# A change to a kernel

A Trainium2 kernel in Tile for eight cores. Each change is traced through the code before it is run; then its result is given, and at the end why.

## The inputs

From the reference program:

~~~python
D_MODEL = 1024
BATCH = 1
SEQ = 256
DEPTH = 2
N_MIXERS = 2
N_HEADS = 16
HEAD_DIM = D_MODEL // N_HEADS
MOBA_BLOCK = 256
MOBA_TOPK = 3
Q_CHUNK = 32
ROPE_THETA = 10000.0
CONV_WIDTH = 3
D_FF = 2816
RMS_EPS = 1e-6
NEG_INF = -1e30
N_CONV_LAYERS = (DEPTH + 1) // 2
N_ATTN_LAYERS = DEPTH // 2
kernel_name = "hybrid_shortconv_moba_convffn"
_drawn_inputs = setup_float32
def setup_float32(seed: int = 0) -> dict:
    key = jax.random.key(0)
    ks = jax.random.split(key, 16)
    D = D_MODEL
    f32 = jnp.float32
    def nrm(k, shape, scale):
        return jax.random.normal(k, shape, dtype=f32) * scale
    return {
        "x": nrm(ks[0], (BATCH, SEQ, D), 1.0),
        "mix_norm": 1.0 + nrm(ks[1], (DEPTH, D), 0.02),
        "sc_w_in": nrm(ks[2], (N_CONV_LAYERS, D, 3 * D), D ** -0.5),
        "sc_w_conv": nrm(ks[3], (N_CONV_LAYERS, CONV_WIDTH, D), CONV_WIDTH ** -0.5),
        "sc_w_out": nrm(ks[4], (N_CONV_LAYERS, D, D), D ** -0.5),
        "moba_w_qkv": nrm(ks[5], (N_ATTN_LAYERS, D, 3 * D), D ** -0.5),
        "moba_w_o": nrm(ks[6], (N_ATTN_LAYERS, D, D), D ** -0.5),
        "ffn_norm": 1.0 + nrm(ks[7], (DEPTH, D), 0.02),
        "ffn_w_up": nrm(ks[8], (DEPTH, D, 2 * D_FF), D ** -0.5),
        "ffn_w_conv": nrm(ks[9], (DEPTH, CONV_WIDTH, 2 * D_FF), CONV_WIDTH ** -0.5),
        "ffn_w_down": nrm(ks[10], (DEPTH, D_FF, D), D_FF ** -0.5),
        "final_norm": 1.0 + nrm(ks[11], (D,), 0.02),
    }
def setup_float32(seed=0):
    import zlib
    import numpy as np
    out = dict(_drawn_inputs(seed))
    spreads = {}
    factors = {'ffn_norm': 3.469, 'final_norm': 2.827}
    for name, (base, spread) in spreads.items():
        noise = np.random.default_rng([zlib.crc32(name.encode()), seed]).standard_normal(out[name].shape)
        drawn = base * np.exp(spread * noise) if base else spread * noise
        out[name] = __import__('jax').numpy.asarray(drawn.astype(out[name].dtype))
    for name, factor in factors.items():
        out[name] = (out[name] * factor).astype(out[name].dtype)
    return out
def setup_inputs():
    return {k: jnp.asarray(v).astype(jnp.bfloat16) for k, v in setup_float32(0).items()}
~~~

## The kernel

This version passes the check below.

~~~python
from contextlib import ExitStack
import numpy as np
import ml_dtypes
import concourse.bass as bass
from concourse import mybir
BF = mybir.dt.bfloat16
F32 = mybir.dt.float32
ACT = mybir.ActivationFunctionType
ALU = mybir.AluOpType
AX = mybir.AxisListType
ENG = mybir.EngineType
D = 1024
S = 256
T = 128
FF = 2816
FO = FF // 8
EPS = 1e-6
ALL8 = ("core_a", "core_b", "hbm")
KT = (128, 128, 96)
def input_shard_spec():
    return {
        "sc_w_out": (None, None, ALL8),
        "sc_w_conv": (None, None, ALL8),
        "ffn_norm": (None, ALL8),
        "moba_w_o": (None, None, ALL8),
        "ffn_w_down": (None, ALL8, None),
    }
def _consts():
    p = np.arange(128)
    mask = np.where(p[None, :] <= p[:, None], 0.0, -1e30).astype(np.float32)
    perm = np.zeros((128, 128), np.float32)
    for i in range(128):
        if (i % 64) < 32:
            perm[i + 32, i] = -1.0
        else:
            perm[i - 32, i] = 1.0
    blk = (p[:, None] % 16 == p[None, :] % 16).astype(np.float32)
    inv = (np.float32(10000.0) ** (-np.arange(32, dtype=np.float32) / np.float32(32))).astype(np.float32)
    ang = np.arange(S, dtype=np.float32)[:, None] * inv[None, :]
    cos = np.cos(ang).astype(np.float32).T[p % 32]
    sin = np.sin(ang).astype(np.float32).T[p % 32]
    return np.concatenate([mask, perm, blk, cos, sin], axis=1).astype(ml_dtypes.bfloat16)
def kernel(tc, ins, outs):
    nc = tc.nc
    pe, ve, sc, gp, sp = nc.tensor, nc.vector, nc.scalar, nc.gpsimd, nc.sync
    out = outs[0]
    cb_d = nc.inline_tensor(_consts(), name="cb_const")
    pid = nc.partition_id()
    with ExitStack() as es:
        wp = es.enter_context(tc.sbuf_pool(name="wp", bufs=1))
        ap = es.enter_context(tc.sbuf_pool(name="ap", bufs=2))
        psP = es.enter_context(tc.psum_pool(name="psP", bufs=5))
        psM = es.enter_context(tc.psum_pool(name="psM", bufs=2))
        psW = es.enter_context(tc.psum_pool(name="psW", bufs=1))
        def W(shape, dt, name):
            return wp.tile(shape, dt, name=name)
        def PS(shape, dt=F32):
            return psP.tile(shape, dt, name="psP")
        def PM(shape, dt=F32):
            return psM.tile(shape, dt, name="psM")
        idt = W([128, 128], BF, "idt")
        ident = idt[:]
        cb = W([128, 896], BF, "cb")
        maskb, perm, cf = cb[:, 0:128], cb[:, 128:256], cb[:, 384:896]
        warm_w = W([128, 512], BF, "warm_w")
        blkf = W([128, 128], F32, "blkf")
        x_sb = W([128, 2, D], BF, "x_sb")
        w_in = [W([128, 8, 128], BF, f"w_in{b}") for b in range(3)]
        w_out = W([128, 8, 128], BF, "w_out")
        w_qkv = [W([128, 8, 128], BF, f"w_qkv{b}") for b in range(3)]
        w_o = W([128, 8, 128], BF, "w_o")
        w_up = [[[W([128, 4, FO], BF, f"w_up{l}{g}{k}") for k in range(2)] for g in range(2)] for l in range(2)]
        w_dn = [[W([128, D], BF, f"w_dn{l}{i}") for i in range(3)] for l in range(2)]
        st0 = W([8, 128], BF, "st0")
        stg = W([3, 128], BF, "stg")
        stc3 = W([3, 128], BF, "stc3")
        stc = W([12, FO], BF, "stc")
        g0T = W([128, 8], F32, "g0T")
        wT = W([128, 6], F32, "wT")
        wC = W([128, 3, 12], F32, "wC")
        gfin = W([128, 128], BF, "gfin")
        dg_sc = W([128, 3, 128], BF, "dg_sc")
        dg = [W([128, 3, 6, 128], BF, f"dg{l}") for l in range(2)]
        onesf = W([128, 128], F32, "onesf")
        onesb = W([128, 128], BF, "onesb")
        expo = W([128, 1], F32, "expo")
        cvb = W([128, 2 + S], BF, "cvb")
        hb = [[W([128, 2, 2 + S], BF, f"hb{l}_{i}") for i in range(3)] for l in range(2)]
        kT = W([128, S], BF, "kT")
        vsb = [W([128, 128], BF, f"vsb{h}") for h in range(2)]
        def G2(shape, dt, name):
            return [W(shape, dt, f"{name}_{h}") for h in range(2)]
        y_s, ev_y = G2([128, T], BF, "y_s"), G2([128, 8, T], BF, "ev_y")
        xg_s = [G2([128, T], BF, f"xg_s{i}") for i in range(3)]
        ev_x = [G2([128, 8, T], BF, f"ev_x{i}") for i in range(3)]
        ss_s = [G2([1, T], F32, f"ss_s{i}") for i in range(3)]
        ev_ss = [G2([8, T], F32, f"ev_ss{i}") for i in range(3)]
        xhi = [G2([128, T], BF, f"xhi{i}") for i in range(3)]
        xlo = [G2([128, T], BF, f"xlo{i}") for i in range(2)]
        ev_x3 = G2([128, 8, 16], BF, "ev_x3")
        p0_s, ev_p0 = G2([128, 8, T], BF, "p0_s"), G2([128, 8, T], BF, "ev_p0")
        o_s, ev_o = G2([128, T], BF, "o_s"), G2([128, 8, T], BF, "ev_o")
        p1_s, ev_p1 = G2([128, D], BF, "p1_s"), G2([128, 8, 128], BF, "ev_p1")
        f_s, ev_f = G2([128, 128], BF, "f_s"), G2([128, D], BF, "ev_f")
        def dep(inst, on):
            tc.add_manual_dep(
                inst.ins, on.ins.name,
                mybir.DependencyInfo(mybir.DependencyClass.Sync, mybir.DependencyReason.DATA), reason="load window",
            )
        def colw(name, l, off, n):
            return ins[name][l, :, bass.ds(pid * n + off, n)].rearrange("(r p) n -> p r n", p=128)
        def first_loads():
            sc.dma_start(out=x_sb[:, 0, :], in_=ins["x"][0, 0:128, :])
            sc.dma_start(out=x_sb[:, 1, :], in_=ins["x"][0, 128:256, :])
            sc.dma_start(out=st0[:], in_=ins["mix_norm"][0, :].rearrange("(r p) -> r p", p=128))
            sc.preload_act_table_set("exp_and_others")
            sp.dma_start(out=w_in[2][:], in_=colw("sc_w_in", 0, 2 * D, 128))
            sp.dma_start(out=stg[2:3, :], in_=ins["mix_norm"][1:2, bass.ds(pid * 128, 128)])
            sp.dma_start(
                out=stc[:],
                in_=ins["ffn_w_conv"].rearrange("l j (g c) -> (l j) g c", g=2)[:, :, bass.ds(pid * FO, FO)],
            )
            for b in (1, 0):
                sp.dma_start(out=w_in[b][:], in_=colw("sc_w_in", 0, b * D, 128))
            sp.dma_start(out=stg[0:2, :], in_=ins["ffn_norm"][:, :])
            sp.dma_start(out=w_out[:], in_=ins["sc_w_out"][0, :, :].rearrange("(p r) n -> p r n", p=128))
        def load_up_piece(l, j, gate):
            g, k = j // 2, j % 2
            d = sp.dma_start(
                out=w_up[l][g][k][:],
                in_=ins["ffn_w_up"][l, 512 * k : 512 * k + 512, bass.ds(pid * FO + g * FF, FO)].rearrange(
                    "(r p) n -> p r n", p=128
                ),
            )
            if gate is not None:
                dep(d, gate)
        def load_dn(l, gate):
            for i in range(3):
                d = sp.dma_start(
                    out=w_dn[l][i][0 : KT[i], :], in_=ins["ffn_w_down"][l, 128 * i : 128 * i + KT[i], :]
                )
                if gate is not None:
                    dep(d, gate)
        def load_qkv(b, gate):
            dep(sp.dma_start(out=w_qkv[b][:], in_=colw("moba_w_qkv", 0, b * D, 128)), gate)
        def load_consts(gate):
            dep(sp.dma_start(out=cb[:], in_=cb_d[:, :]), gate)
        def load_wo(gate):
            dep(sp.dma_start(out=w_o[:], in_=ins["moba_w_o"][0, :, :].rearrange("(p r) n -> p r n", p=128)), gate)
        def load_gfin(gate):
            d = sp.dma_start(
                out=gfin[:],
                in_=ins["final_norm"].rearrange("(q d) -> q d", q=8).unsqueeze(1).broadcast_to([8, 16, 128]),
            )
            dep(d, gate)
        groups = [list(range(8))]
        shared = [t for lst in (ev_y, *ev_x, *ev_ss, ev_x3, ev_p0, ev_o, ev_p1, ev_f) for t in lst]
        cc = es.enter_context(
            tc.collective(replica_groups=groups, shared_outs=[t[:] for t in shared], sems=24)
        )
        slot = iter(range(24))
        def send(dst, src, **kw):
            sem = cc.sems[next(slot)]
            inc = cc.remote_dma_broadcast_einops(dst[:], src, remote_sem=sem, **kw)
            cc.wait_inc(sem, inc, acquire=[dst[:]])
        AG = "R p f -> S p R f"
        AGP = dict(repeat="R (a r) f -> S (R a) r f", sizes={"a": 16, "r": 8})
        ve.memset(warm_w[:], 0.0)
        ve.memset(onesf[:], 1.0)
        ve.memset(onesb[:], 1.0)
        ve.memset(expo[:], -0.5)
        ve.memset(cvb[:, 0:2], 0.0)
        for l in range(2):
            for i in range(3):
                ve.memset(hb[l][i][:, :, 0:2], 0.0)
        def rsq(src, dst, scale=1.0 / D):
            v = ap.tile([128, 1], F32, name="vtmp")
            ve.tensor_scalar(v[:], src, scale, EPS, ALU.mult, ALU.add)
            gp.tensor_tensor(dst, v[:], expo[:], ALU.pow)
        def diag_of(dst, src, pat, m=128):
            gp.affine_select(
                out=dst, in_=src, pattern=pat, compare_op=ALU.is_equal, fill=0.0, base=0, channel_multiplier=-1
            )
        pw = psW.tile([128, 512], F32, name="psW")
        def warm(n):
            for _ in range(n):
                pe.matmul(pw[:], warm_w[:, 0:128], warm_w[:], start=True, stop=True)
        def setup_g0():
            ps = PM([128, 8], BF)
            pe.transpose(ps[:], st0[:], idt[0:8, 0:8])
            ve.tensor_copy(g0T[:], ps[:])
        def setup_gains():
            ps = PM([128, 3], BF)
            pe.transpose(ps[:], stg[:], idt[0:3, 0:3])
            ve.tensor_copy(wT[:, 3:6], ps[:])
        def setup_wc():
            ps = PM([128, 3], BF)
            pe.transpose(ps[:], stc3[:], idt[0:3, 0:3])
            ve.tensor_copy(wT[:, 0:3], ps[:])
        def setup_dgsc():
            diag_of(dg_sc[:], wT[:, 0:3].unsqueeze(2).broadcast_to([128, 3, 128]), [[0, 3], [1, 128]])
        def setup_conv():
            ps = PM([128, 3, 12], BF)
            for i in range(3):
                n = KT[i]
                pe.transpose(ps[0:n, i, :], stc[:, 128 * i : 128 * i + n], idt[0:12, 0:12])
            ve.tensor_copy(wC[:, 0:2, :], ps[:, 0:2, :])
            ve.tensor_copy(wC[0:96, 2, :], ps[0:96, 2, :])
        def setup_diag(l, i):
            n = KT[i]
            diag_of(
                dg[l][0:n, i, :, :], wC[0:n, i, 6 * l : 6 * l + 6].unsqueeze(2).broadcast_to([n, 6, 128]),
                [[0, 6], [1, 128]],
            )
        class Mix:
            def __init__(self, h):
                self.h = h
                self.p = {}
            def sq(self):
                sq = ap.tile([128, D], BF, name="sq")
                self.ss = ap.tile([128, 1], F32, name="ss")
                sc.activation(sq[:], x_sb[:, self.h, :], ACT.Square, accum_out=self.ss[:])
            def pow(self):
                r = ap.tile([128, 1], F32, name="r0")
                rsq(self.ss[:], r[:])
                self.dr = ap.tile([128, 128], BF, name="diagr")
                diag_of(self.dr[:], r[:].broadcast_to([128, 128]), [[1, 128]])
            def rr(self):
                pb = PM([128, 128])
                pe.matmul(pb[:], onesb[:], self.dr[:], start=True, stop=True)
                self.rb = ap.tile([128, 128], F32, name="rb0")
                self.rb2 = ap.tile([128, 128], F32, name="rb2")
                sc.activation(self.rb2[:], pb[:], ACT.Square)
                sc.copy(self.rb[:], pb[:])
            def tr_(self, q):
                if q == 0:
                    self.hT = ap.tile([128, 8, 128], BF, name="hT")
                    self.pt = []
                ps = PS([128, 4, 128], BF)
                for k in range(4):
                    kk = 4 * q + k
                    pe.transpose(ps[:, k, :], x_sb[:, self.h, 128 * kk : 128 * kk + 128], ident)
                self.pt.append(ps)
            def ev(self, q):
                gb = g0T[:, 4 * q : 4 * q + 4].unsqueeze(2).broadcast_to([128, 4, 128])
                ve.tensor_tensor(self.hT[:, 4 * q : 4 * q + 4, :], self.pt[q][:], gb, ALU.mult)
            def mm(self, b):
                self.p[b] = ps = PS([128, 128])
                for k in range(8):
                    pe.matmul(ps[:], w_in[b][:, k, :], self.hT[:, k, :], start=(k == 0), stop=(k == 7))
            def cv(self):
                vv = ap.tile([128, 128], F32, name="vv")
                ve.tensor_tensor(vv[:], self.p[2][:], self.rb2[:], ALU.mult)
                c0 = 2 + T * self.h
                ve.tensor_tensor(cvb[:, c0 : c0 + T], self.p[1][:], vv[:], ALU.mult)
            def conv(self):
                h = self.h
                self.pc = PS([128, 128])
                for j in range(3):
                    pe.matmul(
                        self.pc[:], dg_sc[:, j, :], cvb[:, T * h + j : T * h + j + T], start=(j == 0), stop=(j == 2)
                    )
                self.cr = ap.tile([128, 128], F32, name="cr")
                ve.tensor_tensor(self.cr[:], self.pc[:], self.rb[:], ALU.mult)
            def y(self):
                h = self.h
                i = ve.tensor_tensor(y_s[h][:], self.p[0][:], self.cr[:], ALU.mult)
                send(ev_y[h], y_s[h][:], **AGP)
                return i
        GAIN = (3, 5, 4)
        def emit_x(i, h, ps):
            g = wT[:, GAIN[i] : GAIN[i] + 1]
            inst = ve.tensor_scalar(xg_s[i][h][:], ps[:], g, 0.0, ALU.mult, ALU.add)
            send(ev_x[i][h], xg_s[i][h][:], repeat=AG)
            sq = ap.tile([128, T], BF, name="sqx")
            sc.activation(sq[:], ps[:], ACT.Square)
            return inst, sq, ps
        def ss_x(i, h, st):
            _, sq, ps = st
            pr = PM([1, T])
            pe.matmul(pr[:], onesb[:, 0:1], sq[:], start=True, stop=True)
            inst = sc.copy(ss_s[i][h][:], pr[:])
            send(ev_ss[i][h], ss_s[i][h][:], repeat="R p f -> S (R p) f")
            sc.copy(xhi[i][h][:], ps[:])
            if i < 2:
                ve.tensor_tensor(xlo[i][h][:], ps[:], xhi[i][h][:], ALU.subtract)
            return inst
        def add_res(ps, i, h):
            pe.matmul(ps[:], ident, xhi[i][h][:], start=True, stop=False)
            pe.matmul(ps[:], ident, xlo[i][h][:], start=False, stop=False)
        def r_col(i, h):
            pc = PM([128, 1])
            pe.matmul(pc[:], ev_ss[i][h][:], onesf[0:8, 0:1], start=True, stop=True)
            r = ap.tile([128, 1], F32, name="rcol")
            rsq(pc[:], r[:])
            dr = ap.tile([128, 128], BF, name="diagr")
            diag_of(dr[:], r[:].broadcast_to([128, 128]), [[1, 128]])
            return r, dr
        def r_row(dr):
            pb = PM([128, 128])
            pe.matmul(pb[:], onesb[:], dr[:], start=True, stop=True)
            rb = ap.tile([128, 128], F32, name="rbc")
            sc.copy(rb[:], pb[:])
            return rb
        def s2(h):
            ps = PS([128, T])
            pe.matmul(ps[:], x_sb[:, h, bass.ds(pid * 128, 128)], ident, start=True, stop=False)
            for k in range(8):
                pe.matmul(ps[:], w_out[:, k, :], ev_y[h][:, k, :], start=False, stop=(k == 7))
            return emit_x(0, h, ps)
        class Ffn:
            def __init__(self, l, h, dn):
                self.l, self.h, self.ev = l, h, ev_x[0 if l == 0 else 2][h]
                self.xi = 0 if l == 0 else 2
                self.ps, self.acts, self.pc = {}, [], {}
            def up(self, i, gu):
                n = KT[i]
                if gu == 0:
                    self.ps[i] = PS([128, 2, T])
                ps = self.ps[i]
                for k in range(8):
                    last = pe.matmul(
                        ps[0:n, gu, :], w_up[self.l][gu][k // 4][:, k % 4, 128 * i : 128 * i + n], self.ev[:, k, :],
                        start=(k == 0), stop=(k == 7),
                    )
                return last
            def rc(self):
                self.r, self.dr = r_col(self.xi, self.h)
            def rr(self):
                self.rb = r_row(self.dr)
            def evac(self, i):
                n = KT[i]
                c0 = 2 + T * self.h
                ve.tensor_tensor(
                    hb[self.l][i][0:n, :, c0 : c0 + T], self.ps[i][0:n, :, :],
                    self.rb[0:n, :].unsqueeze(1).broadcast_to([n, 2, T]), ALU.mult,
                )
            def conv(self, i):
                n, h, l = KT[i], self.h, self.l
                pc = PS([128, 2, T])
                for gu in range(2):
                    for j in range(3):
                        pe.matmul(
                            pc[0:n, gu, :], dg[l][0:n, i, 2 * j + gu, 0:n],
                            hb[l][i][0:n, gu, T * h + j : T * h + j + T],
                            start=(j == 0), stop=(j == 2),
                        )
                self.pc[i] = pc
            def gates(self):
                ths, sgs = [], []
                for i in range(3):
                    n, pc = KT[i], self.pc[i]
                    th = ap.tile([128, T], F32, name=f"th{i}")
                    sc.activation(th[0:n, :], pc[0:n, 0, :], ACT.Tanh, scale=0.5)
                    ths.append(th)
                def sg_(i):
                    n, pc = KT[i], self.pc[i]
                    sg = ap.tile([128, T], F32, name=f"sg{i}")
                    ve.scalar_tensor_tensor(sg[0:n, :], ths[i][0:n, :], 1.0, pc[0:n, 0, :], ALU.add, ALU.mult)
                    sgs.append(sg)
                def a_(i):
                    n, pc = KT[i], self.pc[i]
                    a = ap.tile([128, T], BF, name=f"act{i}")
                    ve.scalar_tensor_tensor(a[0:n, :], sgs[i][0:n, :], 0.5, pc[0:n, 1, :], ALU.mult, ALU.mult)
                    self.acts.append(a)
                sg_(0), sg_(1), a_(0), sg_(2), a_(1), a_(2)
            def down(self, q):
                pd = PS([128, 256])
                h = self.h
                if self.l == 0:
                    for m in range(2):
                        for i in range(3):
                            n, c = KT[i], 128 * (2 * q + m)
                            pe.matmul(
                                pd[:, 128 * m : 128 * m + 128], w_dn[0][i][0:n, c : c + 128],
                                self.acts[i][0:n, :], start=(i == 0), stop=(i == 2),
                            )
                else:
                    for i in range(3):
                        n = KT[i]
                        pe.matmul(
                            pd[:], self.acts[i][0:n, :], w_dn[1][i][0:n, 256 * q : 256 * q + 256],
                            start=(i == 0), stop=(i == 2),
                        )
                dst = p0_s[h][:].rearrange("p s t -> p (s t)") if self.l == 0 else p1_s[h][:]
                dst = dst[:, 256 * q : 256 * q + 256]
                last = sc.copy(dst, pd[:]) if q % 2 else ve.tensor_copy(dst, pd[:])
                if q == 3:
                    if self.l == 0:
                        send(ev_p0[h], p0_s[h][:], rearrange="R p S t -> S p R t")
                    else:
                        send(ev_p1[h], p1_s[h][:], rearrange="R (S a) (q d) -> S (q a) R d", sizes={"a": 16, "q": 8})
                return last
        def s4(h):
            ps = PS([128, T])
            add_res(ps, 0, h)
            for k in range(8):
                pe.matmul(ps[:], ident, ev_p0[h][:, k, :], start=False, stop=(k == 7))
            return emit_x(1, h, ps)
        class Attn:
            def __init__(self, h):
                self.h, self.ev = h, ev_x[1][h]
            def qk(self, b):
                p = PS([128, T])
                if b == 0:
                    self.pq = [p]
                else:
                    self.pq.append(p)
                for k in range(8):
                    pe.matmul(p[:], w_qkv[b][:, k, :], self.ev[:, k, :], start=(k == 0), stop=(k == 7))
            def cs(self, b):
                h = self.h
                if b == 0:
                    self.t1 = ap.tile([128, 2, T], BF, name="t1")
                    self.t2 = ap.tile([128, 2, T], BF, name="t2")
                for t, o in ((self.t1, 0), (self.t2, S)):
                    ve.tensor_tensor(t[:, b, :], self.pq[b][:], cf[:, o + T * h : o + T * h + T], ALU.mult)
            def v(self):
                self.pv = PS([128, 128])
                for k in range(8):
                    pe.matmul(self.pv[:], self.ev[:, k, :], w_qkv[2][:, k, :], start=(k == 0), stop=(k == 7))
            def rc(self):
                self.r, self.dr = r_col(1, self.h)
                self.r8 = ap.tile([128, 1], F32, name="r8")
                ve.tensor_scalar(self.r8[:], self.r[:], 0.125, 0.0, ALU.mult, ALU.add)
            def rr(self):
                self.rb = r_row(self.dr)
            def rope(self, b):
                pr = PS([128, T])
                pe.matmul(pr[:], ident, self.t1[:, b, :], start=True, stop=False)
                pe.matmul(pr[:], perm, self.t2[:, b, :], start=False, stop=True)
                if b == 0:
                    self.qT = ap.tile([128, T], BF, name="qT")
                    sc.copy(self.qT[:], pr[:])
                else:
                    self.pr = pr
            def kv(self):
                h = self.h
                ve.tensor_tensor(kT[:, T * h : T * h + T], self.pr[:], self.rb[:], ALU.mult)
            def vs(self):
                sc.activation(vsb[self.h][:], self.pv[:], ACT.Copy, scale=self.r[:])
            def scores(self):
                h = self.h
                nk = T * (h + 1)
                mx = ap.tile([128, 2], F32, name="mx")
                nm = ap.tile([128, 2], F32, name="nm")
                l = ap.tile([128, 2], F32, name="lsum")
                rl = ap.tile([128, 2], F32, name="rl")
                self.P = P = ap.tile([128, 2, S], BF, name="P")
                ss = [PS([128, S]) for _ in range(2)]
                for e in range(2):
                    pe.matmul(
                        ss[e][:, 0:nk], self.qT[64 * e : 64 * e + 64, :], kT[64 * e : 64 * e + 64, 0:nk],
                        start=True, stop=False,
                    )
                    pe.matmul(ss[e][:, T * h : T * h + T], ident, maskb, start=False, stop=True)
                for e in range(2):
                    ve.reduce_max(mx[:, e : e + 1], ss[e][:, 0:nk], axis=AX.X)
                    ve.tensor_scalar(nm[:, e : e + 1], mx[:, e : e + 1], self.r8[:], -1.0, ALU.mult, ALU.mult)
                    sc.activation(
                        P[:, e, 0:nk], ss[e][:, 0:nk], ACT.Exp, bias=nm[:, e : e + 1], scale=self.r8[:],
                        accum_out=l[:, e : e + 1],
                    )
                for e in range(2):
                    ve.reciprocal(rl[:, e : e + 1], l[:, e : e + 1])
                    ve.tensor_scalar(P[:, e, 0:nk], P[:, e, 0:nk], rl[:, e : e + 1], 0.0, ALU.mult, ALU.add)
            def tr(self, e):
                h = self.h
                if e == 0:
                    self.PT = ap.tile([128, 2, 2, 128], BF, name="PT")
                pt = PS([128, 2, 128], BF)
                for kb in range(h + 1):
                    pe.transpose(pt[:, kb, :], self.P[:, e, 128 * kb : 128 * kb + 128], ident)
                (sc.copy if e else ve.tensor_copy)(self.PT[:, e, 0 : h + 1, :], pt[:, 0 : h + 1, :])
            def pv_(self):
                h = self.h
                po = PS([128, 128])
                for e in range(2):
                    for kb in range(h + 1):
                        pe.matmul(
                            po[64 * e : 64 * e + 64, :], vsb[kb][:, 64 * e : 64 * e + 64], self.PT[:, e, kb, :],
                            start=(kb == 0), stop=(kb == h),
                        )
                last = ve.tensor_copy(o_s[h][:], po[:])
                send(ev_o[h], o_s[h][:], **AGP)
                return last
        def s6(h):
            ps = PS([128, T])
            add_res(ps, 1, h)
            for k in range(8):
                pe.matmul(ps[:], w_o[:, k, :], ev_o[h][:, k, :], start=False, stop=(k == 7))
            return emit_x(2, h, ps)
        def s6b(h, st):
            inst = ss_x(2, h, st)
            send(ev_x3[h], xhi[2][h][:].rearrange("p (s a) -> p s a", a=16), rearrange="R p S a -> S p R a")
            return inst
        class Fin:
            def __init__(self, h):
                self.h = h
            def sum(self):
                h = self.h
                self.ps = ps = PS([128, 128])
                pe.matmul(ps[:], ev_x3[h][:].rearrange("p q a -> p (q a)"), ident, start=True, stop=False)
                for k in range(8):
                    pe.matmul(ps[:], ident, ev_p1[h][:, k, :], start=False, stop=(k == 7))
                sq = ap.tile([128, 128], F32, name="sqf")
                self.ss = ap.tile([128, 1], F32, name="ssf")
                sc.activation(sq[:], ps[:], ACT.Square, accum_out=self.ss[:])
            def fin(self):
                h = self.h
                pc = PM([128, 1])
                pe.matmul(pc[:], blkf[:], self.ss[:], start=True, stop=True)
                r = ap.tile([128, 1], F32, name="rfin")
                rsq(pc[:], r[:])
                ve.scalar_tensor_tensor(f_s[h][:], self.ps[:], r[:], gfin[:], ALU.mult, ALU.mult)
                send(ev_f[h], f_s[h][:], repeat="R (q a) d -> S (R a) (q d)", sizes={"a": 16, "q": 8})
                sp.dma_start(out=out[0, T * h : T * h + T, :], in_=ev_f[h][:])
        with tc.manual_schedule(engines={ENG.PE, ENG.Activation, ENG.DVE, ENG.Pool, ENG.SP}):
            first_loads()
            diag_of(ident, onesf[:], [[1, 128]])
            load_up_piece(0, 0, None)
            warm(5)
            A, B = Mix(0), Mix(1)
            A.sq()
            sc.dma_start(out=stc3[:], in_=ins["sc_w_conv"][0, :, :])
            A.tr_(0), A.tr_(1)
            setup_g0()
            A.pow()
            A.ev(0), A.ev(1)
            warm(1)
            B.sq()
            B.tr_(0), B.tr_(1)
            B.ev(0)
            B.pow()
            B.ev(1)
            warm(1)
            A.rr()
            A.mm(2)
            setup_wc()
            setup_dgsc()
            setup_conv()
            A.mm(1)
            B.mm(2)
            A.cv()
            setup_diag(0, 0)
            setup_diag(0, 1)
            B.rr()
            A.conv()
            A.mm(0)
            yA = A.y()
            setup_gains()
            setup_diag(0, 2)
            setup_diag(1, 0)
            for j in range(1, 3):
                load_up_piece(0, j, yA)
            B.mm(1)
            B.cv()
            B.conv()
            B.mm(0)
            warm(2)
            a = s2(0)
            load_up_piece(0, 3, a[0])
            ss_x(0, 0, a)
            yB = B.y()
            load_dn(0, yB)
            setup_diag(1, 1)
            warm(3)
            A, B = Ffn(0, 0, None), Ffn(0, 1, None)
            A.up(0, 0), A.up(1, 0), A.up(2, 0)
            A.rc()
            b = s2(1)
            A.up(0, 1)
            A.rr()
            ssb = ss_x(0, 1, b)
            for i in range(3):
                load_qkv(i, ssb)
            setup_diag(1, 2)
            A.evac(0)
            A.up(1, 1)
            A.up(2, 1)
            A.evac(1), A.evac(2)
            for i in range(3):
                A.conv(i)
            A.gates()
            B.up(0, 0), B.up(1, 0), B.up(2, 0)
            B.rc()
            for q in range(4):
                e = A.down(q)
            load_consts(e), load_wo(e)
            B.up(0, 1), B.rr(), B.up(1, 1)
            B.evac(0), B.evac(1)
            B.up(2, 1)
            B.evac(2)
            a = s4(0)
            sa = ss_x(1, 0, a)
            for j in range(4):
                load_up_piece(1, j, sa)
            for i in range(3):
                B.conv(i)
            B.gates()
            C, D_ = Attn(0), Attn(1)
            C.qk(0)
            C.rc()
            C.cs(0)
            C.qk(1)
            C.cs(1)
            B.down(0), B.down(1)
            C.rope(0)
            C.rope(1)
            C.rr()
            C.kv()
            C.v()
            C.vs()
            C.scores()
            B.down(2), B.down(3)
            ve.tensor_copy(blkf[:], cb[:, 256:384])
            C.tr(0)
            C.tr(1)
            C.pv_()
            b = s4(1)
            ss_x(1, 1, b)
            warm(1)
            a = s6(0)
            sa = s6b(0, a)
            load_dn(1, sa)
            load_gfin(sa)
            D_.qk(0)
            D_.cs(0)
            D_.rc()
            D_.qk(1)
            D_.cs(1)
            D_.v()
            D_.rope(0)
            D_.rope(1)
            D_.rr()
            D_.kv()
            D_.vs()
            D_.scores()
            FA, FB = Fin(0), Fin(1)
            A, B = Ffn(1, 0, None), Ffn(1, 1, None)
            A.up(0, 0), A.up(1, 0)
            A.rc()
            D_.tr(0)
            A.up(2, 0)
            D_.tr(1)
            A.rr()
            D_.pv_()
            A.up(0, 1)
            A.evac(0)
            A.up(1, 1)
            A.evac(1)
            A.up(2, 1)
            A.evac(2)
            for i in range(3):
                A.conv(i)
            A.gates()
            b = s6(1)
            for q in range(4):
                A.down(q)
            s6b(1, b)
            B.up(0, 0), B.up(1, 0)
            B.rc()
            B.up(2, 0)
            FA.sum()
            B.rr()
            B.up(0, 1)
            FA.fin()
            B.evac(0)
            B.up(1, 1), B.up(2, 1)
            B.evac(1), B.evac(2)
            for i in range(3):
                B.conv(i)
            B.gates()
            for q in range(4):
                B.down(q)
            FB.sum()
            FB.fin()
~~~

## The check

Each version is built for the chip and then run in the instruction-level simulator with its race detector on. The run must end, and the outputs must be finite and agree with the reference within bounds. A version can fail by a data race, a semaphore race, a deadlock, NaN or inf, wrong values, a read of memory that it has not written, or a refusal by the build. The simulator fills memory that was never written with NaN and refuses most reads of bytes that still belong to an earlier tile. Tile gives a tile its slot at its first write; tiles of one tag take their slots in the order in which the code first writes them, while other ready work may be reordered; a deadlock over slots is found when the kernel is built. The race detector takes semaphore waits and drains, with what follows from them, as order. Queue order serves between TensorE's matmuls and transposes, except in the row-tile case below; on another engine it does not order a compute instruction's write after an earlier compute instruction's read, whatever the distance. It also counts as data races, when nothing orders them, two engines on one PSUM bank and 32-partition quadrant, reads included; two matmuls from different row tiles of one tiling mode into one bank and quadrant; and two Pool instructions in which different Q7 cores both read or both write the same 16 partitions, the cores being counted from each operand's start partition. A wait on an engine's compute instruction covers its earlier compute instructions. Most reads of SBUF or PSUM bytes last written under another tensor's name are refused, padding included.

## Change 1, to the kernel above

~~~diff
--- before.py
+++ after.py
@@ -49,15 +49,14 @@
     with ExitStack() as es:
         wp = es.enter_context(tc.sbuf_pool(name="wp", bufs=1))
         ap = es.enter_context(tc.sbuf_pool(name="ap", bufs=2))
-        psP = es.enter_context(tc.psum_pool(name="psP", bufs=5))
-        psM = es.enter_context(tc.psum_pool(name="psM", bufs=2))
-        psW = es.enter_context(tc.psum_pool(name="psW", bufs=1))
+        psP = es.enter_context(tc.psum_pool(name="psP", bufs=4))
+        psU = es.enter_context(tc.psum_pool(name="psU", bufs=4))
         def W(shape, dt, name):
             return wp.tile(shape, dt, name=name)
         def PS(shape, dt=F32):
             return psP.tile(shape, dt, name="psP")
-        def PM(shape, dt=F32):
-            return psM.tile(shape, dt, name="psM")
+        def PU(shape, dt=F32):
+            return psU.tile(shape, dt, name="psU")
         idt = W([128, 128], BF, "idt")
         ident = idt[:]
         cb = W([128, 896], BF, "cb")
@@ -98,7 +97,7 @@
         xhi = [G2([128, T], BF, f"xhi{i}") for i in range(3)]
         xlo = [G2([128, T], BF, f"xlo{i}") for i in range(2)]
         ev_x3 = G2([128, 8, 16], BF, "ev_x3")
-        p0_s, ev_p0 = G2([128, 8, T], BF, "p0_s"), G2([128, 8, T], BF, "ev_p0")
+        p0_s, ev_p0 = G2([128, D], BF, "p0_s"), G2([128, 8, T], BF, "ev_p0")
         o_s, ev_o = G2([128, T], BF, "o_s"), G2([128, 8, T], BF, "ev_o")
         p1_s, ev_p1 = G2([128, D], BF, "p1_s"), G2([128, 8, 128], BF, "ev_p1")
         f_s, ev_f = G2([128, 128], BF, "f_s"), G2([128, D], BF, "ev_f")
@@ -181,26 +180,26 @@
             gp.affine_select(
                 out=dst, in_=src, pattern=pat, compare_op=ALU.is_equal, fill=0.0, base=0, channel_multiplier=-1
             )
-        pw = psW.tile([128, 512], F32, name="psW")
-        def warm(n):
+        def warm(n, alloc=PS):
+            pw = alloc([128, 512])
             for _ in range(n):
                 pe.matmul(pw[:], warm_w[:, 0:128], warm_w[:], start=True, stop=True)
         def setup_g0():
-            ps = PM([128, 8], BF)
+            ps = PS([128, 8], BF)
             pe.transpose(ps[:], st0[:], idt[0:8, 0:8])
             ve.tensor_copy(g0T[:], ps[:])
         def setup_gains():
-            ps = PM([128, 3], BF)
+            ps = PS([128, 3], BF)
             pe.transpose(ps[:], stg[:], idt[0:3, 0:3])
             ve.tensor_copy(wT[:, 3:6], ps[:])
         def setup_wc():
-            ps = PM([128, 3], BF)
+            ps = PS([128, 3], BF)
             pe.transpose(ps[:], stc3[:], idt[0:3, 0:3])
             ve.tensor_copy(wT[:, 0:3], ps[:])
         def setup_dgsc():
             diag_of(dg_sc[:], wT[:, 0:3].unsqueeze(2).broadcast_to([128, 3, 128]), [[0, 3], [1, 128]])
         def setup_conv():
-            ps = PM([128, 3, 12], BF)
+            ps = PS([128, 3, 12], BF)
             for i in range(3):
                 n = KT[i]
                 pe.transpose(ps[0:n, i, :], stc[:, 128 * i : 128 * i + n], idt[0:12, 0:12])
@@ -226,7 +225,7 @@
                 self.dr = ap.tile([128, 128], BF, name="diagr")
                 diag_of(self.dr[:], r[:].broadcast_to([128, 128]), [[1, 128]])
             def rr(self):
-                pb = PM([128, 128])
+                pb = PS([128, 128])
                 pe.matmul(pb[:], onesb[:], self.dr[:], start=True, stop=True)
                 self.rb = ap.tile([128, 128], F32, name="rb0")
                 self.rb2 = ap.tile([128, 128], F32, name="rb2")
@@ -245,7 +244,7 @@
                 gb = g0T[:, 4 * q : 4 * q + 4].unsqueeze(2).broadcast_to([128, 4, 128])
                 ve.tensor_tensor(self.hT[:, 4 * q : 4 * q + 4, :], self.pt[q][:], gb, ALU.mult)
             def mm(self, b):
-                self.p[b] = ps = PS([128, 128])
+                self.p[b] = ps = PU([128, 128])
                 for k in range(8):
                     pe.matmul(ps[:], w_in[b][:, k, :], self.hT[:, k, :], start=(k == 0), stop=(k == 7))
             def cv(self):
@@ -277,7 +276,7 @@
             return inst, sq, ps
         def ss_x(i, h, st):
             _, sq, ps = st
-            pr = PM([1, T])
+            pr = PS([1, T])
             pe.matmul(pr[:], onesb[:, 0:1], sq[:], start=True, stop=True)
             inst = sc.copy(ss_s[i][h][:], pr[:])
             send(ev_ss[i][h], ss_s[i][h][:], repeat="R p f -> S (R p) f")
@@ -289,7 +288,7 @@
             pe.matmul(ps[:], ident, xhi[i][h][:], start=True, stop=False)
             pe.matmul(ps[:], ident, xlo[i][h][:], start=False, stop=False)
         def r_col(i, h):
-            pc = PM([128, 1])
+            pc = PS([128, 1])
             pe.matmul(pc[:], ev_ss[i][h][:], onesf[0:8, 0:1], start=True, stop=True)
             r = ap.tile([128, 1], F32, name="rcol")
             rsq(pc[:], r[:])
@@ -297,7 +296,7 @@
             diag_of(dr[:], r[:].broadcast_to([128, 128]), [[1, 128]])
             return r, dr
         def r_row(dr):
-            pb = PM([128, 128])
+            pb = PS([128, 128])
             pe.matmul(pb[:], onesb[:], dr[:], start=True, stop=True)
             rb = ap.tile([128, 128], F32, name="rbc")
             sc.copy(rb[:], pb[:])
@@ -316,7 +315,7 @@
             def up(self, i, gu):
                 n = KT[i]
                 if gu == 0:
-                    self.ps[i] = PS([128, 2, T])
+                    self.ps[i] = PU([128, 2, T])
                 ps = self.ps[i]
                 for k in range(8):
                     last = pe.matmul(
@@ -337,7 +336,7 @@
                 )
             def conv(self, i):
                 n, h, l = KT[i], self.h, self.l
-                pc = PS([128, 2, T])
+                pc = PU([128, 2, T])
                 for gu in range(2):
                     for j in range(3):
                         pe.matmul(
@@ -364,38 +363,30 @@
                     ve.scalar_tensor_tensor(a[0:n, :], sgs[i][0:n, :], 0.5, pc[0:n, 1, :], ALU.mult, ALU.mult)
                     self.acts.append(a)
                 sg_(0), sg_(1), a_(0), sg_(2), a_(1), a_(2)
-            def down(self, q):
-                pd = PS([128, 256])
-                h = self.h
+            def down(self, i):
+                n, h, a = KT[i], self.h, self.acts[i]
+                if i == 0:
+                    self.pd = [PS([128, 256]) for _ in range(4)]
+                dst = p0_s[h] if self.l == 0 else p1_s[h]
+                for q in range(4):
+                    pd, c = self.pd[q], 256 * q
+                    pe.matmul(
+                        pd[:], a[0:n, :], w_dn[self.l][i][0:n, c : c + 256], start=(i == 0), stop=(i == 2),
+                    )
+                    if i == 2:
+                        last = (sc.copy if q % 2 else ve.tensor_copy)(dst[:, c : c + 256], pd[:])
+                if i < 2:
+                    return None
                 if self.l == 0:
-                    for m in range(2):
-                        for i in range(3):
-                            n, c = KT[i], 128 * (2 * q + m)
-                            pe.matmul(
-                                pd[:, 128 * m : 128 * m + 128], w_dn[0][i][0:n, c : c + 128],
-                                self.acts[i][0:n, :], start=(i == 0), stop=(i == 2),
-                            )
+                    send(ev_p0[h], p0_s[h][:], rearrange="R t (S d) -> S t R d", sizes={"d": 128})
                 else:
-                    for i in range(3):
-                        n = KT[i]
-                        pe.matmul(
-                            pd[:], self.acts[i][0:n, :], w_dn[1][i][0:n, 256 * q : 256 * q + 256],
-                            start=(i == 0), stop=(i == 2),
-                        )
-                dst = p0_s[h][:].rearrange("p s t -> p (s t)") if self.l == 0 else p1_s[h][:]
-                dst = dst[:, 256 * q : 256 * q + 256]
-                last = sc.copy(dst, pd[:]) if q % 2 else ve.tensor_copy(dst, pd[:])
-                if q == 3:
-                    if self.l == 0:
-                        send(ev_p0[h], p0_s[h][:], rearrange="R p S t -> S p R t")
-                    else:
-                        send(ev_p1[h], p1_s[h][:], rearrange="R (S a) (q d) -> S (q a) R d", sizes={"a": 16, "q": 8})
+                    send(ev_p1[h], p1_s[h][:], rearrange="R (S a) (q d) -> S (q a) R d", sizes={"a": 16, "q": 8})
                 return last
         def s4(h):
             ps = PS([128, T])
             add_res(ps, 0, h)
             for k in range(8):
-                pe.matmul(ps[:], ident, ev_p0[h][:, k, :], start=False, stop=(k == 7))
+                pe.matmul(ps[:], ev_p0[h][:, k, :], ident, start=False, stop=(k == 7))
             return emit_x(1, h, ps)
         class Attn:
             def __init__(self, h):
@@ -421,10 +412,10 @@
                     pe.matmul(self.pv[:], self.ev[:, k, :], w_qkv[2][:, k, :], start=(k == 0), stop=(k == 7))
             def rc(self):
                 self.r, self.dr = r_col(1, self.h)
+            def rr(self):
+                self.rb = r_row(self.dr)
                 self.r8 = ap.tile([128, 1], F32, name="r8")
                 ve.tensor_scalar(self.r8[:], self.r[:], 0.125, 0.0, ALU.mult, ALU.add)
-            def rr(self):
-                self.rb = r_row(self.dr)
             def rope(self, b):
                 pr = PS([128, T])
                 pe.matmul(pr[:], ident, self.t1[:, b, :], start=True, stop=False)
@@ -508,7 +499,7 @@
                 sc.activation(sq[:], ps[:], ACT.Square, accum_out=self.ss[:])
             def fin(self):
                 h = self.h
-                pc = PM([128, 1])
+                pc = PS([128, 1])
                 pe.matmul(pc[:], blkf[:], self.ss[:], start=True, stop=True)
                 r = ap.tile([128, 1], F32, name="rfin")
                 rsq(pc[:], r[:])
@@ -519,7 +510,7 @@
             first_loads()
             diag_of(ident, onesf[:], [[1, 128]])
             load_up_piece(0, 0, None)
-            warm(5)
+            warm(5, PU)
             A, B = Mix(0), Mix(1)
             A.sq()
             sc.dma_start(out=stc3[:], in_=ins["sc_w_conv"][0, :, :])
@@ -527,13 +518,13 @@
             setup_g0()
             A.pow()
             A.ev(0), A.ev(1)
-            warm(1)
+            warm(1, PU)
             B.sq()
             B.tr_(0), B.tr_(1)
             B.ev(0)
             B.pow()
             B.ev(1)
-            warm(1)
+            warm(1, PU)
             A.rr()
             A.mm(2)
             setup_wc()
@@ -559,12 +550,13 @@
             B.mm(0)
             warm(2)
             a = s2(0)
-            load_up_piece(0, 3, a[0])
-            ss_x(0, 0, a)
+            warm(2)
+            ssa = ss_x(0, 0, a)
+            load_up_piece(0, 3, ssa)
             yB = B.y()
             load_dn(0, yB)
             setup_diag(1, 1)
-            warm(3)
+            warm(2)
             A, B = Ffn(0, 0, None), Ffn(0, 1, None)
             A.up(0, 0), A.up(1, 0), A.up(2, 0)
             A.rc()
@@ -582,21 +574,25 @@
             for i in range(3):
                 A.conv(i)
             A.gates()
-            B.up(0, 0), B.up(1, 0), B.up(2, 0)
             B.rc()
-            for q in range(4):
-                e = A.down(q)
+            B.up(0, 0)
+            A.down(0)
+            B.up(1, 0)
+            A.down(1)
+            B.up(2, 0)
+            e = A.down(2)
             load_consts(e), load_wo(e)
             B.up(0, 1), B.rr(), B.up(1, 1)
             B.evac(0), B.evac(1)
             B.up(2, 1)
             B.evac(2)
+            B.conv(0)
             a = s4(0)
+            B.conv(1)
             sa = ss_x(1, 0, a)
             for j in range(4):
                 load_up_piece(1, j, sa)
-            for i in range(3):
-                B.conv(i)
+            B.conv(2)
             B.gates()
             C, D_ = Attn(0), Attn(1)
             C.qk(0)
@@ -604,7 +600,9 @@
             C.cs(0)
             C.qk(1)
             C.cs(1)
-            B.down(0), B.down(1)
+            B.down(0)
+            B.down(1)
+            B.down(2)
             C.rope(0)
             C.rope(1)
             C.rr()
@@ -612,42 +610,44 @@
             C.v()
             C.vs()
             C.scores()
-            B.down(2), B.down(3)
+            warm(1)
+            C.tr(0)
+            warm(1)
+            C.tr(1)
+            b = s4(1)
+            C.pv_()
+            warm(1)
+            ss_x(1, 1, b)
             ve.tensor_copy(blkf[:], cb[:, 256:384])
-            C.tr(0)
-            C.tr(1)
-            C.pv_()
-            b = s4(1)
-            ss_x(1, 1, b)
-            warm(1)
+            warm(2)
             a = s6(0)
+            D_.qk(0)
             sa = s6b(0, a)
             load_dn(1, sa)
             load_gfin(sa)
-            D_.qk(0)
             D_.cs(0)
             D_.rc()
             D_.qk(1)
             D_.cs(1)
+            D_.rope(0)
             D_.v()
-            D_.rope(0)
             D_.rope(1)
             D_.rr()
             D_.kv()
             D_.vs()
-            D_.scores()
             FA, FB = Fin(0), Fin(1)
             A, B = Ffn(1, 0, None), Ffn(1, 1, None)
-            A.up(0, 0), A.up(1, 0)
+            A.up(0, 0)
+            D_.scores()
             A.rc()
+            A.up(1, 0), A.up(2, 0)
+            A.rr()
             D_.tr(0)
-            A.up(2, 0)
+            A.up(0, 1)
             D_.tr(1)
-            A.rr()
+            A.up(1, 1)
             D_.pv_()
-            A.up(0, 1)
             A.evac(0)
-            A.up(1, 1)
             A.evac(1)
             A.up(2, 1)
             A.evac(2)
@@ -655,9 +655,11 @@
                 A.conv(i)
             A.gates()
             b = s6(1)
-            for q in range(4):
-                A.down(q)
+            warm(1)
             s6b(1, b)
+            A.down(0)
+            A.down(1)
+            A.down(2)
             B.up(0, 0), B.up(1, 0)
             B.rc()
             B.up(2, 0)
@@ -671,7 +673,7 @@
             for i in range(3):
                 B.conv(i)
             B.gates()
-            for q in range(4):
-                B.down(q)
+            for i in range(3):
+                B.down(i)
             FB.sum()
             FB.fin()
~~~

### Trace

1. The hunks, in order.
   - Pools: `psP` goes from 5 to 4 banks. `psM` (2) and `psW` (1) go, and `psU` (4) comes in.
   - `p0_s` becomes [128, D].
   - `warm` draws a tile per call. The setup tiles, `rr`, `ss_x`, `r_col`, `r_row` and `fin` move to tag `psP`.
   - `mm`, `up` and Ffn `conv` move to `psU`.
   - `down` takes i and holds four tiles. Layer 0 flips its operands, the `ev_p0` rearrange changes, and `s4` swaps its operands.
   - `r8` moves from `rc` to `rr`.
   - The schedule: warms, the gate `ssa`, interleaved `down`, `conv`, `tr`, `s4`, `s6b`, `scores` and `up`.

2. PSUM space. 4 + 4 = 8 banks. The largest tile, `alloc([128, 512])` in F32, is 2048 bytes, one bank. The Trainium skill's PSUM page gives 8 banks of 2 KiB, so the pools fit exactly.

3. Slots of `psU`: can a PE write wait for a reader that is emitted later? Numbering in first-write order:
   - U1 to U3 are the warms and U4 is A.mm(2).
   - U5 A.mm(1) takes U1 and U6 B.mm(2) takes U2. U7 A.mm(0) takes U3.
   - U8 B.mm(1) needs U4, read by `A.cv()`, already emitted. U9 B.mm(0) needs U5, the same.
   - U10 to U12, A.up, need U6 (`B.cv`), U7 (`A.y`) and U8 (`B.cv`), all earlier.
   - U13 to U15, A.conv, need U9 (`B.y`, earlier), then U10 and U11 (`evac(0)`, `evac(1)`).
   - U16 B.up(0,0) needs U12 (`evac(2)`). U17 and U18 need U13 and U14, read in `A.gates()`.
   - U19 B.conv(0) needs U15 (`A.gates`). U20 and U21 need B's evacs of U16 and U17, emitted before.
   - In layer 1, U22 to U24 need U18 (evac), U19 and U20 (`B.gates`). U25 to U27 need U21, U22 and U23, all read earlier.
   - U28 to U33 repeat that pattern: U24 evac(2), U25 to U27 `A.gates`, U28 and U29 B's evacs.
   Every wait points backward.

4. Slots of `psP`, first part.
   - P1, P2 A.tr_; P3 g0; P4, P5 B.tr_. By P5, P1's reader, `A.ev(0)`, is already emitted.
   - P6 A.rr, P7 wc, P8 conv setup, P9 B.rr (needs P5, `B.ev(1)`), P10 A.conv, P11 gains, P12 B.conv.
   - P13 warm; P14 s2(0), needing P10 (`cr`). P15 warm, P16 ss_x, needing P12 (`cr` of B). P17 warm.
   - By P18, A.rc, P14's last readers, in `ss_x(0, 0, a)`, are emitted already.
   - P19 s2(1), P20 A.rr, P21 ss_x, P22 B.rc.

5. The four tiles of `down`, which live from i = 0 to i = 2 and so take the whole tag. Is any other `psP` tile first written between `A.down(0)` and `A.down(2)`? Between them stand only `B.up(1, 0)` and `B.up(2, 0)`, which use `psU`. P23 to P26 need P19 (its `ss_x` is emitted), P20, P21 and P22 (`rsq` in `B.rc()`, emitted just above). For layer 0's B, down(0) to down(2) are adjacent: P33 to P36 need P29 (ss_x), P30 (`C.cs(0)`), P31 (`rsq`) and P32 (`C.cs(1)`), all above. The hold never meets a request of its own tag.

6. `psP`, the rest.
   - P27 B.rr, P28 s4(0), P29 ss, P30 qk(0), P31 C.rc, P32 qk(1); P28's readers are in `ss_x(1, 0, a)`, above.
   - P37, P38 rope, P39 rr, P40 v, P41, P42 scores; P38 is read by `C.kv()` before P42.
   - P43 warm, P44 tr(0) (needs P40, `C.vs`), P45 warm, P46 tr(1), P47 s4(1), P48 po, P49 warm, P50 ss_x.
   - P51 warm: `ss_x(1, 1, b)`, which reads P47, is above. P52 s6(0), P53 D_.qk(0), P54 ss in `s6b`, P55 rc.
   - P56 qk(1): P52 is read in `s6b(0, a)`, above. P57 rope(0) needs P53, `D_.cs(0)`.
   - P58 v, P59 rope(1), P60 rr (needs P56, `cs(1)`), P61, P62 scores, P63 A.rc (needs P59, `D_.kv`), P64, P65, P66, P67 po.
   - P68 s6(1), P69 warm, P70 ss. P71 to P74 down: together they need P68, read in `s6b(1, b)`, which now precedes `A.down(0)`.
   - P75 B.rc, P76 FA.sum, P77, P78. P79 to P82 down: together they need P76, read by `FA.fin()`, emitted. P83, P84 close it.
   No forward wait appears.

7. Bank conflicts and accumulation. Each `pd[q]` is its own bank, so the `start` of one q cannot clear another's bits, and the interleaved `B.up` matmuls land in other banks. The copies split `sc.copy` for odd q and `ve.tensor_copy` for even q, never one bank. The i = 2 matmul has K = 96 from partition 0, in queue order with the rest of its group. A warm tile has no reader; its slot passes on to another PE write, where MATMULs complete in program order by the PSUM page. A 32-row matmul such as `r_col` after a warm (P55 after P51) is of another tiling mode, not another row tile of one mode.

8. Values of layer 0 `down`. `pe.matmul(pd[:], a[0:n, :], w_dn[self.l][i][0:n, c : c + 256])` gives acts.T @ w: 128 tokens by 256 model columns. q = 0 fills columns 0:256 of `p0_s`, q = 3 fills 768:1024. "R t (S d) -> S t R d" with d = 128 sends core S columns 128S to 128S+127, landing as `ev_p0[t, R, d]`, shape [128, 8, 128]. `pe.matmul(ps[:], ev_p0[h][:, k, :], ident` then gives ev.T, that is [d, t], summed over R. This is the layout of `add_res` (d on partitions) and of `wT`. Both operands are bf16 in SBUF, the output F32 in PSUM. Two flips cancel, correctly.

9. Does the builder accept "(S d)" on a free dimension? The builder's source is not printed. The p1 rearrange groups S with another axis, and the older p0 form had S on a free dimension, so the notation is expressible; the sizes divide, 1024 = 8 x 128. The 24 sends remain: y 2, x 6, ss 6, x3 2, p0 2, o 2, p1 2, f 2. Every core issues them in one order.

10. Moved reads. `r8` is written in `rr`, read in `scores`; both `C.rr()` and `D_.rr()` precede. It reads `self.r`, tag rcol: C's and D_'s tiles end at `vs`, before the later `r_col` calls that reuse those two slots. `diagr` and `rbc` alternate in the same way, each reader before the second next allocation. `act` tiles: A's are read by `A.down(2)` before `B.gates()` and long before layer 1's.
    `s4(1)` before `C.pv_()` reads `ev_p0[1]`, sent in `B.down(2)` above. `D_.qk(0)` before `s6b(0)` reads `ev_x[1][1]`, sent by `s4(1)`. `blkf` is copied before `FA.fin`. `A.evac(0)` and `A.evac(1)` follow `A.up(0, 1)`, `A.up(1, 1)` and `A.rr()`. `B.conv(0)` follows `B.evac(0)`.

11. Gates. `ssa` is the `sc.copy` instruction returned by `ss_x`, emitted before `load_up_piece(0, 3, ssa)`, and `A.up(0, 1)` comes after that load. `e = A.down(2)` returns `last`, the q = 3 copy; `None` comes back only for i < 2 and is never used as a gate.

12. Weighing. No fault was found. The riskiest new access is the four-bank hold of `down` in a four-slot tag; `B.rc()` ahead of `A.down(0)`, with only `psU` work between the parts, closes it. The flipped p0 path is closed by `pe.matmul(ps[:], ev_p0[h][:, k, :], ident`. What remains is the unseen parsing of the new rearrange. The forecast is that the version passes.

Verdict before the run: it passes the check (chance of passing: 88 in 100).

### Result

The version passed the check.

## Why change 1 passed

A near version deadlocked:

~~~text
concourse.bass_interp.DeadlockException: Deadlock detected!
Tile psP_613 (needed by I-614, InstMatmult from kernel.py::292) is waiting for a slot of tag 'psP' (without tag= or offset=, a tile's tag is its name) of pool 'psP' (bufs=4); all of that tag's slots are held by psP_592, psP_593, psP_594, psP_595.
If the tiles on a line above must be live at the same time, raise bufs= for their tag or give some of them another tag.
Core 0, ins I-617, InstTensorScalarPtr from kernel.py::177 deadlocked waiting for instruction I-614, InstMatmult from kernel.py::292 to complete in instruction I-617
[cut]
~~~

From that version to this one (the hunks that bear on the fault; 4 others are left out):

~~~diff
--- before.py
+++ after.py
@@ -582,8 +575,8 @@
                 A.conv(i)
             A.gates()
+            B.rc()
             B.up(0, 0)
             A.down(0)
             B.up(1, 0)
-            B.rc()
             A.down(1)
             B.up(2, 0)
@@ -605,8 +598,8 @@
             C.qk(0)
             C.rc()
-            B.down(0)
             C.cs(0)
             C.qk(1)
             C.cs(1)
+            B.down(0)
             B.down(1)
             B.down(2)
@@ -662,8 +655,9 @@
                 A.conv(i)
             A.gates()
+            b = s6(1)
+            warm(1)
+            s6b(1, b)
             A.down(0)
-            b = s6(1)
             A.down(1)
-            s6b(1, b)
             A.down(2)
             B.up(0, 0), B.up(1, 0)
~~~

The tightest place is `self.pd = [PS([128, 256]) for _ in range(4)]`: from `i == 0` until the copies at `i == 2`, one `down` holds all four slots of `psP`. Any other `psP` tile first written on TensorE in that window waits for copies fed by matmuls later in the same queue. The rule comes from the code (`bufs=4`) and the message.

The near version broke it in layer 0 by putting `B.rc()` between `A.down(0)` and `A.down(1)`. `r_col` asks for `PS([128, 1])`. The message fits: psP_613 waits while psP_592 to psP_595 hold the tag, and I-617 waits for I-614. Counted in the version that passed, `kernel.py::292` is the matmul of `r_col` and `kernel.py::177` the `ve.tensor_scalar` of `rsq`, as the instruction kinds in the message agree. In the near version this `B.rc()` is the only `r_col` call inside a hold, so it is the site.

Here `B.rc()` comes before `A.down(0)`, and only `B.up(1, 0)` and `B.up(2, 0)`, which use `psU`, fall between the parts.

The near version had two more such places: `C.qk(1)` after `B.down(0)`, and `s6(1)` and `s6b(1, b)` among the layer 1 `A.down` calls. By the same rule each would block; not run separately. Here all three stand before `down(0)`.

The message is Tile's slot finding, so that version gave no program for a chip.

The trace in hindsight. The forecast was right. Step 5 decided it: it asked which `psP` tile is first written between `A.down(0)` and `A.down(2)` and found only `psU` work. Step 6 did the same for layer 1, where P71 to P74 need P67 to P70: P67, P68 and P70 are read above, and P69 is a warm tile without a reader. Recounted: 84 tiles of `psP`, 33 of `psU`, 24 sends, 8 banks.



Step 9 left the new rearrange "R t (S d) -> S t R d" to an unprinted builder; the pass settles that it is accepted and that its layout agrees with the swapped operands in `s4`.

To carry over. When, under `tc.manual_schedule`, a change makes a routine hold every slot of a PSUM tag across several calls, list each tile of that tag first written between its first and last call; one needed on the same TensorE queue before the releasing copies deadlocks.
